# Earlier loading of half of the output-projection weight into dead attention memory, and a new order of the Vector engine's work in each attention step

A Trainium2 kernel in raw Bass, reviewed for correctness before it was run.

## The reference

~~~python
import math
import jax, jax.numpy as jnp
from jax import lax
import numpy as np
D_MODEL = 1024
BATCH = 1
SEQ = 1024
DEPTH = 1
DEC_BATCH = 1
DEC_SEQ = 512
PAST_LEN = 128
HEAD_DIM = 64
NA_HEADS = 8
WG_HEADS = 8
WG_KV_HEADS = 2
WG_GROUP = WG_HEADS // WG_KV_HEADS
NA_WIDTH = NA_HEADS * HEAD_DIM
WG_WIDTH = WG_HEADS * HEAD_DIM
WG_KV_WIDTH = WG_KV_HEADS * HEAD_DIM
MIX_WIDTH = NA_WIDTH + WG_WIDTH
IN_WIDTH = 3 * NA_WIDTH + WG_WIDTH + 2 * WG_KV_WIDTH
D_FF = -(-8 * D_MODEL // (3 * 256)) * 256
GRID_W = 64
NA_WIN_ROWS = 8
NA_WIN_COLS = 16
N_META = 16
WINDOW = 128
BLOCK = 128
T5_BUCKETS = 32
T5_MAX_DIST = 128
EPS = 1e-6
NEG_INF = -1e30
SPLITS = (NA_WIDTH, 2 * NA_WIDTH, 3 * NA_WIDTH, 3 * NA_WIDTH + WG_WIDTH,
          3 * NA_WIDTH + WG_WIDTH + WG_KV_WIDTH)
kernel_name = "hybrid_na_swa_encoder"
def _rmsnorm(x, g):
    xf = x.astype(jnp.float32)
    y = xf * lax.rsqrt(jnp.mean(xf * xf, axis=-1, keepdims=True) + EPS)
    return (y * g.astype(jnp.float32)).astype(x.dtype)
def _t5_bucket(rel):
    half = T5_BUCKETS // 2
    max_exact = half // 2
    ret = jnp.where(rel > 0, half, 0)
    n = jnp.abs(rel)
    nf = jnp.maximum(n, 1).astype(jnp.float32)
    large = max_exact + (jnp.log(nf / max_exact) / math.log(T5_MAX_DIST / max_exact)
                         * (half - max_exact)).astype(jnp.int32)
    large = jnp.minimum(large, half - 1)
    return ret + jnp.where(n < max_exact, n, large)
def _softmax_with_sink(logits, sink):
    s = jnp.broadcast_to(sink, logits.shape[:-1] + (1,))
    p = jax.nn.softmax(jnp.concatenate([logits, s], axis=-1), axis=-1)
    return p[..., :-1]
def _neighbourhood_attn(q, k, v, rpb):
    B, L = q.shape[0], q.shape[1]
    N = L - N_META
    rows = N // GRID_W
    wr = min(NA_WIN_ROWS, rows)
    wc = NA_WIN_COLS
    scale = HEAD_DIM ** -0.5
    qm, km, vm = q[:, :N_META], k[:, :N_META], v[:, :N_META]
    qg = q[:, N_META:].reshape(B, rows, GRID_W, NA_HEADS, HEAD_DIM)
    kg = k[:, N_META:].reshape(B, rows, GRID_W, NA_HEADS, HEAD_DIM)
    vg = v[:, N_META:].reshape(B, rows, GRID_W, NA_HEADS, HEAD_DIM)
    row_start = jnp.clip(jnp.arange(rows) - wr // 2, 0, rows - wr)
    cols = jnp.arange(GRID_W)
    col_start = jnp.clip(cols - wc // 2, 0, GRID_W - wc)
    col_idx = col_start[:, None] + jnp.arange(wc)[None, :]
    dcol = col_idx - cols[:, None]
    rpb32 = rpb.astype(jnp.float32)
    def row_fn(r):
        rs = row_start[r]
        q_r = lax.dynamic_index_in_dim(qg, r, axis=1, keepdims=False)
        k_rows = lax.dynamic_slice_in_dim(kg, rs, wr, axis=1)
        v_rows = lax.dynamic_slice_in_dim(vg, rs, wr, axis=1)
        k_win = k_rows[:, :, col_idx]
        v_win = v_rows[:, :, col_idx]
        drow = rs + jnp.arange(wr) - r
        bias = rpb32[:, drow[None, :, None] + NA_WIN_ROWS - 1,
                     dcol[:, None, :] + NA_WIN_COLS - 1]
        s_win = jnp.einsum('bqhd,bwqchd->bhqwc', q_r, k_win).astype(jnp.float32) * scale + bias[None]
        s_meta = jnp.einsum('bqhd,bmhd->bhqm', q_r, km).astype(jnp.float32) * scale
        logits = jnp.concatenate([s_meta, s_win.reshape(B, NA_HEADS, GRID_W, wr * wc)], axis=-1)
        p = jax.nn.softmax(logits, axis=-1).astype(v.dtype)
        p_meta = p[..., :N_META]
        p_win = p[..., N_META:].reshape(B, NA_HEADS, GRID_W, wr, wc)
        return (jnp.einsum('bhqm,bmhd->bqhd', p_meta, vm)
                + jnp.einsum('bhqwc,bwqchd->bqhd', p_win, v_win))
    out = lax.map(row_fn, jnp.arange(rows))
    out = out.transpose(1, 0, 2, 3, 4).reshape(B, N, NA_WIDTH)
    s_m = jnp.einsum('bmhd,bnhd->bhmn', qm, km).astype(jnp.float32) * scale
    p_m = jax.nn.softmax(s_m, axis=-1).astype(v.dtype)
    out_m = jnp.einsum('bhmn,bnhd->bmhd', p_m, vm).reshape(B, N_META, NA_WIDTH)
    return jnp.concatenate([out_m, out], axis=1)
def _windowed_gqa(q, k, v, t5_table, sink):
    B, L = q.shape[0], q.shape[1]
    N = L - N_META
    nblk = N // BLOCK
    scale = HEAD_DIM ** -0.5
    t5 = t5_table.astype(jnp.float32)
    sink_b = sink.astype(jnp.float32).reshape(WG_KV_HEADS, WG_GROUP, 1, 1)
    qm, km, vm = q[:, :N_META], k[:, :N_META], v[:, :N_META]
    qr, kr, vr = q[:, N_META:], k[:, N_META:], v[:, N_META:]
    qb = qr.reshape(B, nblk, BLOCK, WG_KV_HEADS, WG_GROUP, HEAD_DIM)
    pad = ((0, 0), (BLOCK, BLOCK), (0, 0), (0, 0))
    kp = jnp.pad(kr, pad)
    vp = jnp.pad(vr, pad)
    band_idx = jnp.arange(nblk)[:, None] * BLOCK + jnp.arange(3 * BLOCK)[None, :]
    kb = kp[:, band_idx]
    vb = vp[:, band_idx]
    i = jnp.arange(BLOCK)
    j = jnp.arange(3 * BLOCK)
    rel_band = (j[None, :] - BLOCK) - i[:, None]
    s_idx = jnp.arange(nblk)[:, None, None] * BLOCK - BLOCK + j[None, None, :]
    mask = (s_idx >= 0) & (s_idx < N) & (jnp.abs(rel_band)[None] <= WINDOW)
    bias_band = t5[_t5_bucket(rel_band)].transpose(2, 0, 1).reshape(
        WG_KV_HEADS, WG_GROUP, BLOCK, 3 * BLOCK)
    s_band = jnp.einsum('bnihgd,bnjhd->bnhgij', qb, kb).astype(jnp.float32) * scale + bias_band
    s_band = jnp.where(mask[None, :, None, None], s_band, NEG_INF)
    t_pos = jnp.arange(nblk)[:, None] * BLOCK + i[None, :]
    rel_meta = jnp.arange(N_META)[None, None, :] - (N_META + t_pos[:, :, None])
    bias_meta = t5[_t5_bucket(rel_meta)].transpose(0, 3, 1, 2).reshape(
        nblk, WG_KV_HEADS, WG_GROUP, BLOCK, N_META)
    s_meta = jnp.einsum('bnihgd,bmhd->bnhgim', qb, km).astype(jnp.float32) * scale + bias_meta[None]
    p = _softmax_with_sink(jnp.concatenate([s_meta, s_band], axis=-1), sink_b).astype(v.dtype)
    out = (jnp.einsum('bnhgim,bmhd->bnihgd', p[..., :N_META], vm)
           + jnp.einsum('bnhgij,bnjhd->bnihgd', p[..., N_META:], vb))
    out = out.reshape(B, N, WG_WIDTH)
    qmg = qm.reshape(B, N_META, WG_KV_HEADS, WG_GROUP, HEAD_DIM)
    k_mq = jnp.concatenate([km, kr[:, :BLOCK]], axis=1)
    v_mq = jnp.concatenate([vm, vr[:, :BLOCK]], axis=1)
    qpos = jnp.arange(N_META)
    kpos = jnp.arange(N_META + BLOCK)
    rel_m = kpos[None, :] - qpos[:, None]
    mask_m = (kpos[None, :] < N_META) | (jnp.abs(rel_m) <= WINDOW)
    bias_m = t5[_t5_bucket(rel_m)].transpose(2, 0, 1).reshape(
        WG_KV_HEADS, WG_GROUP, N_META, N_META + BLOCK)
    s_m = jnp.einsum('bmhgd,bjhd->bhgmj', qmg, k_mq).astype(jnp.float32) * scale + bias_m
    s_m = jnp.where(mask_m, s_m, NEG_INF)
    p_m = _softmax_with_sink(s_m, sink_b).astype(v.dtype)
    out_m = jnp.einsum('bhgmj,bjhd->bmhgd', p_m, v_mq).reshape(B, N_META, WG_WIDTH)
    return jnp.concatenate([out_m, out], axis=1)
def _layer(x, t5_table, norm1_g, w_in, qn_a_g, kn_a_g, rpb_a, qn_b_g, kn_b_g, sink_b,
           outn_a_g, outn_b_g, w_out, norm2_g, w_gate, w_up, w_down):
    B, L = x.shape[0], x.shape[1]
    h = _rmsnorm(x, norm1_g)
    proj = h @ w_in
    qa, ka, va, qb, kb, vb = jnp.split(proj, SPLITS, axis=-1)
    qa = _rmsnorm(qa.reshape(B, L, NA_HEADS, HEAD_DIM), qn_a_g)
    ka = _rmsnorm(ka.reshape(B, L, NA_HEADS, HEAD_DIM), kn_a_g)
    va = va.reshape(B, L, NA_HEADS, HEAD_DIM)
    qb = _rmsnorm(qb.reshape(B, L, WG_HEADS, HEAD_DIM), qn_b_g)
    kb = _rmsnorm(kb.reshape(B, L, WG_KV_HEADS, HEAD_DIM), kn_b_g)
    vb = vb.reshape(B, L, WG_KV_HEADS, HEAD_DIM)
    oa = _neighbourhood_attn(qa, ka, va, rpb_a)
    ob = _windowed_gqa(qb, kb, vb, t5_table, sink_b)
    mix = jnp.concatenate([_rmsnorm(oa, outn_a_g), _rmsnorm(ob, outn_b_g)], axis=-1)
    x = x + mix @ w_out
    h = _rmsnorm(x, norm2_g)
    x = x + (jax.nn.silu(h @ w_gate) * (h @ w_up)) @ w_down
    return x
def _encode(x, meta_tokens, t5_table, norm1_g, w_in, qn_a_g, kn_a_g, rpb_a, qn_b_g, kn_b_g,
            sink_b, outn_a_g, outn_b_g, w_out, norm2_g, w_gate, w_up, w_down):
    B = x.shape[0]
    meta = jnp.broadcast_to(meta_tokens[None].astype(x.dtype), (B, N_META, x.shape[-1]))
    h = jnp.concatenate([meta, x], axis=1)
    for l in range(DEPTH):
        h = _layer(h, t5_table, norm1_g[l], w_in[l], qn_a_g[l], kn_a_g[l], rpb_a[l],
                   qn_b_g[l], kn_b_g[l], sink_b[l], outn_a_g[l], outn_b_g[l], w_out[l],
                   norm2_g[l], w_gate[l], w_up[l], w_down[l])
    return h[:, N_META:]
def setup_inputs(seed: int = 0) -> dict:
    key = jax.random.key(seed)
    ks = jax.random.split(key, 20)
    f32 = jnp.float32
    def nrm(k, shape, scale):
        return jax.random.normal(k, shape, f32) * scale
    def gain(k, shape):
        return 1.0 + 0.02 * jax.random.normal(k, shape, f32)
    return {
        "x_prompt": nrm(ks[0], (BATCH, SEQ, D_MODEL), 1.0),
        "x_sample": nrm(ks[1], (DEC_BATCH, DEC_SEQ, D_MODEL), 1.0),
        "meta_tokens": nrm(ks[2], (N_META, D_MODEL), 1.0),
        "t5_table": nrm(ks[3], (T5_BUCKETS, WG_HEADS), 0.1),
        "norm1_g": gain(ks[4], (DEPTH, D_MODEL)),
        "w_in": nrm(ks[5], (DEPTH, D_MODEL, IN_WIDTH), D_MODEL ** -0.5),
        "qn_a_g": gain(ks[6], (DEPTH, HEAD_DIM)),
        "kn_a_g": gain(ks[7], (DEPTH, HEAD_DIM)),
        "rpb_a": nrm(ks[8], (DEPTH, NA_HEADS, 2 * NA_WIN_ROWS - 1, 2 * NA_WIN_COLS - 1), 0.1),
        "qn_b_g": gain(ks[9], (DEPTH, HEAD_DIM)),
        "kn_b_g": gain(ks[10], (DEPTH, HEAD_DIM)),
        "sink_b": nrm(ks[11], (DEPTH, WG_HEADS), 0.5),
        "outn_a_g": gain(ks[12], (DEPTH, NA_WIDTH)),
        "outn_b_g": gain(ks[13], (DEPTH, WG_WIDTH)),
        "w_out": nrm(ks[14], (DEPTH, MIX_WIDTH, D_MODEL), MIX_WIDTH ** -0.5),
        "norm2_g": gain(ks[15], (DEPTH, D_MODEL)),
        "w_gate": nrm(ks[16], (DEPTH, D_MODEL, D_FF), D_MODEL ** -0.5),
        "w_up": nrm(ks[17], (DEPTH, D_MODEL, D_FF), D_MODEL ** -0.5),
        "w_down": nrm(ks[18], (DEPTH, D_FF, D_MODEL), D_FF ** -0.5),
    }
def reference(x_prompt, x_sample, meta_tokens, t5_table, norm1_g, w_in, qn_a_g, kn_a_g, rpb_a,
              qn_b_g, kn_b_g, sink_b, outn_a_g, outn_b_g, w_out, norm2_g, w_gate, w_up, w_down):
    y_prompt = _encode(x_prompt, meta_tokens, t5_table, norm1_g, w_in, qn_a_g, kn_a_g, rpb_a,
                       qn_b_g, kn_b_g, sink_b, outn_a_g, outn_b_g, w_out, norm2_g,
                       w_gate, w_up, w_down)
    y_sample = _encode(x_sample, meta_tokens, t5_table, norm1_g, w_in, qn_a_g, kn_a_g, rpb_a,
                       qn_b_g, kn_b_g, sink_b, outn_a_g, outn_b_g, w_out, norm2_g,
                       w_gate, w_up, w_down)
    return (y_prompt, y_sample)
_drawn_inputs = setup_inputs
def setup_inputs(seed=0):
    import zlib
    import numpy as np
    out = dict(_drawn_inputs(seed))
    spreads = {}
    factors = {'qn_a_g': 4.822,
     'kn_a_g': 5.285,
     'qn_b_g': 4.968,
     'kn_b_g': 4.933,
     'sink_b': 8.0,
     'outn_a_g': 15.765,
     'outn_b_g': 15.586,
     'norm2_g': 5.117,
     't5_table': 3.443,
     'rpb_a': 3.094}
    for name, (base, spread) in spreads.items():
        noise = np.random.default_rng([zlib.crc32(name.encode()), seed]).standard_normal(out[name].shape)
        drawn = base * np.exp(spread * noise) if base else spread * noise
        out[name] = __import__('jax').numpy.asarray(drawn.astype(out[name].dtype))
    for name, factor in factors.items():
        out[name] = (out[name] * factor).astype(out[name].dtype)
    return out
~~~

## The kernel before

This version passed the check below.

Parts that the change does not touch are left out, as marked.

~~~python
from contextlib import ExitStack
import numpy as np
import concourse.bass as bass
from concourse import mybir
F32 = mybir.dt.float32
F32R = mybir.dt.float32r
ALU = mybir.AluOpType
ACT = mybir.ActivationFunctionType
P = 128
D = 1024
KT = D // P
SEG = 512
NSEG = 3
NA = 8
HD = 64
META = 16
FF = 2816
NF = FF // P
GRID = 64
SCALE = HD ** -0.5
EPS = 1e-6
WIN = 384
MK = META + 2
KEYS = MK + WIN
SLOTS = NA + 4
SEG_TILES = SEG // P
GEO = {"prompt": (16, 8), "sample": (8, 16)}
NT = {"prompt": 8, "sample": 4}
SEGS = {"prompt": (0, 1), "sample": (2,)}
PAD_A = 32
LEN_A = 800
LEN_BM = 144
LEN_B = 656
REL_M = 271
REL_B = 767
LEN_T5 = REL_M + REL_B
MASKED = -1e30
STEP = {"prompt": 3, "sample": 4}
PT_SET = {"prompt": 0, "sample": 12}
PT_CHUNKS = 29
PHASES = [("prompt", "A"), ("prompt", "B"), ("sample", "A"), ("sample", "B")]
# ... lines 42 to 45 left out
def hybrid_encoder_layer(nc, x_prompt, x_sample, meta_tokens, t5_table, norm1_g, w_in, qn_a_g, kn_a_g,
# ... lines 47 to 51 left out
    BASE, END = 16512, 229344
    def at(name, shape, dtype, offset):
        size = 4
        for s in shape[1:]:
# ... lines 56 to 58 left out
    class Region:
        def __init__(self, offset):
            self.offset = offset
        def __call__(self, name, shape, dtype=F32):
# ... lines 63 to 79 left out
    group_rms = [r(f"group_rms{i}", [P, 2]) for i in range(2)]
    small = r.offset
    qm = r("qm", [P, NSEG, KT, SEG])
    qm_at = [small + g * KT * SEG * 4 for g in range(NSEG)]
    kall = r("kall", [P, SLOTS, 2 * SEG], F32R)
    kmeta = r("kmeta", [P, SLOTS, MK], F32R)
    v_at = r.offset
    vh, vl = r("vh", [P, 8, 640], F32R), r("vl", [P, 8, 640], F32R)
    vmh, vml = r("vmh", [P, 640], F32R), r("vml", [P, 640], F32R)
    rest = r.offset
    s = Region(qm_at[1])
    line_a = s("line_a", [48, LEN_A])
# ... lines 92 to 104 left out
    wl = [s(f"wl{i}", [P, KT, P], F32R) for i in range(2)]
    tmp = s.offset
    raw = [s(f"raw{i}", [P, SEG + META]) for i in range(2)]
    vtm = s("vtm", [P, P])
    junk1 = [at("junk1p", [P, D], F32, qm_at[2] + 4 * (SEG + META) * 4), at("junk1s", [P, D], F32, tmp)]
    sq_of, rt_of = [], []
    for n, where in (("p", qm_at[2]), ("s", v_at + 4 * 640 * 4)):
        s = Region(where)
        sq_of.append([s(f"sq_{n}{i}", [P, SEG + META]) for i in range(2)])
        rt_of.append([s(f"rt_{n}{i}", [P, SEG + META]) for i in range(2)])
    s = Region(rest)
    s2 = Region(qm_at[2])
    qs = {"prompt": [[s2(f"qs_p{i}{j}", [P, 2 * SEG], F32R) for j in "hl"] for i in range(2)]}
    s2 = Region(v_at + 4 * 640 * 4)
    qs["sample"] = [[s2(f"qs_s{i}{j}", [P, SEG], F32R) for j in "hl"] for i in range(2)]
    bias = [s(f"bias{i}", [P, 3, KEYS]) for i in range(2)]
    bias_rows = s("bias_rows", [P, 3, WIN])
    mask_a = s("mask_a", [P, 3, WIN])
    logit = s("logit", [P, 4, KEYS])
    pmeta = s("pmeta", [P, 2, P])
    pth, ptl = s("pth", [P, PT_CHUNKS, P], F32R), s("ptl", [P, PT_CHUNKS, P], F32R)
    vsh, vsl = s("vsh", [P, 8, HD], F32R), s("vsl", [P, 8, HD], F32R)
    pmh, pml = s("pmh", [P, P], F32R), s("pml", [P, P], F32R)
    bdh, bdl = s("bdh", [P, SEG], F32R), s("bdl", [P, SEG], F32R)
    negm = s("negm", [P, 2, 8])
    lsum = s("lsum", [P, 2, 8])
    rinv = s("rinv", [P, 2, 8])
    s = Region(qm_at[2] + KT * SEG * 4)
    woh, wol = s("woh", [P, KT, D], F32R), s("wol", [P, KT, D], F32R)
    msh = [s(f"msh{i}", [P, KT, P], F32R) for i in range(2)]
    msl = [s(f"msl{i}", [P, KT, P], F32R) for i in range(2)]
    junk2 = s("junk2", [P, D])
    xn = [s(f"xn{i}", [P, D]) for i in range(2)]
    g2 = s("g2", [P, D])
    osq = s("osq", [P, KT, P])
    osum = [s(f"osum{i}", [P, 2, P]) for i in range(2)]
    y_at = END - BASE - 12 * D * 4
    y_at -= y_at % 32
    assert s.offset <= y_at
    y = at("y", [P, 12, D], F32, y_at)
    raw_at = y_at - 2 * KT * P * 4
    assert s.offset <= raw_at
    graw, uraw = at("graw", [P, KT, P], F32, raw_at), at("uraw", [P, KT, P], F32, raw_at + KT * P * 4)
    s = Region(small)
    assert s.offset == qm_at[0]
    h2h, h2l = s("h2h", [P, NSEG, KT, SEG], F32R), s("h2l", [P, NSEG, KT, SEG], F32R)
    draw = s("draw", [P, KT, P])
    gh, gl, uh, ul, dh, dl = (s(n, [P, KT, P], F32R) for n in ("gh", "gl", "uh", "ul", "dh", "dl"))
    s2 = Region(s.offset)
    h2t = s2("h2t", [P, KT, SEG], F32R)
    act_f = s("act_f", [P, NSEG * SEG])
    acth, actl = s("acth", [P, NSEG * SEG], F32R), s("actl", [P, NSEG * SEG], F32R)
    assert s.offset <= raw_at
    line_a_dram = nc.dram_tensor("line_a_dram", [6, NA, LEN_A], F32, kind="Internal").ap()
    line_b_dram = nc.dram_tensor("line_b_dram", [3, NA, LEN_B], F32, kind="Internal").ap()
    table_a = nc.dram_tensor("table_a", [2, 3, NA, P, WIN], F32, kind="Internal").ap()
    table_b = nc.dram_tensor("table_b", [3, NA, P, KEYS], F32, kind="Internal").ap()
    with ExitStack() as ctx:
        bank = [ctx.enter_context(nc.psum_tensor(f"bank{i}", [P, 512], F32)) for i in range(8)]
        def sem(name):
            return ctx.enter_context(nc.semaphore(name))
# ... lines 166 to 289 left out
        END_OF = {}
# ... lines 291 to 363 left out
        class Att:
            def __init__(self, a):
# ... lines 366 to 373 left out
                self.qs = qs[self.seq]
            def tile(self, p, hh, t):
                return TILE0[self.a] + (2 * p + hh) * self.nt + t
            def head(self, p, hh):
# ... lines 378 to 451 left out
        def steps(eng, at_, step):
# ... lines 453 to 459 left out
            for t in range(at_.last + 1):
                step(4, 0, t, False, True)
        def back(at_, p, hh, t, lag, now, before):
            if t >= lag:
                return (p, hh, t - lag) if now else None
            if not before:
                return None
            return (p, 0, t - lag + at_.nt) if hh == 1 else (p - 1, 1, t - lag + at_.nt)
        def head_before(p, hh):
            return (p, 0) if hh == 1 else (p - 1, 1)
        def mix_tile(i, slot):
            flat = qm[:, :, :, :].rearrange("p g k c -> p g (k c)")
            seg = flat[:, bass.ds(i // 2, 1), :].rearrange("p o (k c) -> p (o k) c", k=KT)
            return seg[:, :, bass.ds((i % 2) * 2 * P + slot * P, P)]
        def wrapped(p):
            return p % 4
        UP_BANKS = [bank[5], bank[3], bank[4]]
        def down_bank(t, half):
            return [bank[3], bank[4], bank[6], bank[7]][2 * (t % 2) + half]
        blk = ctx.enter_context(nc.Block())
        @blk.sync
        def _(sp):
            def norm_first(g):
                for m, rows, _, src in norm_tiles(g)[:3]:
                    sp.dma_start(xt[g][m % 3][0:rows, :], src).then_inc(x_in[m % 3], 16)
                sp.dma_start(g1[g][:, :], norm1_g.broadcast_to((P, D))).then_inc(g_in, 16)
            def norm_rest(g):
                for m, rows, _, src in norm_tiles(g)[3:]:
                    sp.wait_ge(turned, 2 * (m - 3) + 2)
# ... lines 489 to 509 left out
            with nc.allow_non_contiguous_dma("bias rows of 31 and per-head gains"):
# ... lines 511 to 530 left out
                for q, seq in enumerate(("prompt", "sample")):
                    R, W = GEO[seq]
# ... lines 533 to 543 left out
                        dst = dst.rearrange("p (a b) -> p a b", b=3 * W)[:, :, 0:n]
                        sp.dma_start(dst, rpb_a[0, :, :, c0 + 15:c0 + 15 + n]).then_inc(line_in, 16)
                        n_a += 1
                sp.wait_ge(line_in, 16 * n_a)
                sp.dma_start(line_a_dram.rearrange("a h l -> (a h) l"), line_a[:, :]).then_inc(line_out, 16)
                sp.wait_ge(line_sum, 1)
                for k in range(3):
                    m0 = P if k == 0 else 0
                    b0 = REL_M + (256, 128, 0)[k]
                    sp.dma_start(line_b_dram[k, :, 0:LEN_BM], line_b[:, m0:m0 + LEN_BM]).then_inc(line_out, 16)
                    sp.dma_start(line_b_dram[k, :, LEN_BM:LEN_BM + 511], line_b[:, b0:b0 + 511]).then_inc(line_out, 16)
                weight_loads(0)
            def attention_loads(a):
                A = Att(a)
                if A.group == "A":
                    sp.dma_start(mask_a[:, :, :], c_mask_a[0 if A.seq == "prompt" else 1]).then_inc(att_const, 16)
                if A.group == "B":
                    sp.wait_ge(table_b_out, 16 * 2)
                else:
                    sp.wait_ge(table_a_out[a // 2], 16 * A.cols)
                def load(p, hh):
                    dst, src = A.bias_load(p, hh)
                    sp.dma_start(dst, src).then_inc(bias_in[hh], 16)
                def room(p, hh):
                    if A.group == "A":
                        sp.wait_ge(bias_ready, 9 * (a // 2) + 2 * p + hh + 2)
                    else:
                        sp.wait_ge(maxed, A.tile(p, hh, A.nt - 1) + 1)
                load(0, 0)
                if A.group == "A":
                    room(0, -1)
                load(0, 1)
                with sp.Fori(0, 3) as p:
                    for hh in range(2):
                        room(p, hh)
                        load(p + 1, hh)
                room(3, 0)
                load(0, 0)
                sp.wait_ge(bias_in[0], 16 * 5 * (a + 1))
                phase_end(sp, END_OF[f"att{a}"])
            sp.wait_ge(w_lo, 18)
            first_weights(1)
            norm_rest(1)
            phase_end(sp, END_OF["norm1"])
            weight_loads(1)
            phase_end(sp, END_OF["proj1"])
            for a in (0, 1):
                attention_loads(a)
            norm_first(2)
            first_weights(2)
            norm_rest(2)
# ... lines 595 to 600 left out
            up_cols = w_up[0].rearrange("(k p) c -> p k c", p=P)
            def ffn_gate_up(f, first):
                for dst, src, s_in, s_free in ((graw, gate_cols[:, :, bass.ds(f * P, P)], gate_in, gate_lo),
                                               (uraw, up_cols[:, :, bass.ds(f * P, P)], up_in, up_lo)):
                    if not first:
                        sp.wait_ge(s_free, f)
                    sp.dma_start(dst[:, :, :], src).then_inc(s_in, 16)
            def ffn_down(f, first):
                if not first:
                    sp.wait_ge(down_lo, f)
                sp.dma_start(draw[:, :, :].rearrange("p k c -> p (k c)"),
                             w_down[0, bass.ds(f * P, P), :]).then_inc(down_in, 16)
            for k in range(KT):
                sp.dma_start(y[:, 4 + k, :], w_out[0, k * P:(k + 1) * P, :]).then_inc(wo_in[k], 16)
            sp.dma_start(g2[:, :], norm2_g.broadcast_to((P, D))).then_inc(g2_in, 16)
            x_tiles = [x_of[q].rearrange("(t p) d -> p t d", p=P) for q in ("prompt", "sample")]
            sp.dma_start(y[:, 0:4, :], x_tiles[0][:, 0:4, :]).then_inc(y_in[0], 16)
            sp.wait_ge(wo_lo, KT)
            sp.dma_start(y[:, 4:8, :], x_tiles[0][:, 4:8, :]).then_inc(y_in[1], 16)
            sp.dma_start(y[:, 8:12, :], x_tiles[1]).then_inc(y_in[2], 16)
            ffn_gate_up(0, True)
            phase_end(sp, END_OF["mix"])
            ffn_down(0, True)
            with sp.Fori(1, NF) as f:
                ffn_gate_up(f, False)
                ffn_down(f, False)
# ... lines 627 to 632 left out
        def _(pool):
            pool.memset(line_a[:, :], 0.0).then_inc(line_zero, 1)
            def project(g):
                def weight_lo(it):
                    for slot in range(2):
                        pool.wait_ge(w_hi, 18 * g + it * 2 + slot + 1)
                        pool.tensor_tensor(wl[slot][:, :, :], wraw[slot][:, :, :], f32(wh[slot][:, :, :]),
                                           ALU.subtract).then_inc(w_lo, 1)
                def body(it, kind, i):
                    if kind != "kvb":
# ... lines 643 to 648 left out
            def attention(a):
                A = Att(a)
# ... lines 651 to 659 left out
                def masks(p, hh):
# ... lines 661 to 663 left out
                    if not (isinstance(p, int) and p == 0):
                        pool.wait_ge(maxed, A.tile(p, hh, 0) - nt)
# ... lines 666 to 676 left out
                def step(p, hh, t, now, before):
                    if now and t == 1:
                        if hh == 1 or before:
                            masks(p + hh, 1 - hh)
                    if now and t == 2 and hh == 1:
                        if A.group == "A":
                            pool.wait_ge(bias_ready, 9 * (a // 2) + 2 * p + hh + 2)
# ... lines 684 to 686 left out
                    if now and t == 3:
                        h = A.tile(p, hh, 0)
                        waits_apart(pool, (pv_done, h if A.seq == "prompt" else h - nt))
                        pool.tensor_copy(A.v_stage(hh)[1], A.v_of(p, hh)[1]).then_inc(v_staged_lo, 1)
                    if now and t == nt - 1:
                        h = A.head(p, hh)
                        waits_apart(pool, (o_done, h))
                        col = (p * 2 + hh) * HD if A.group == "A" else (p // 2) * HD + 512
                        for src, dst in ((vmh, bdh), (vml, bdl)):
                            v = f32(src[:, bass.ds(col, HD)]).rearrange("p (o d) -> p o d", o=1)
                            own = block[:, 0:nt].rearrange("p (t o) -> p t o", o=1)
                            op = pool.tensor_tensor(
                                dst[:, 0:nt * HD].rearrange("p (t d) -> p t d", d=HD),
                                v.broadcast_to((P, nt, HD)), own.broadcast_to((P, nt, HD)), ALU.mult)
                        op.then_inc(vm_ready, 1)
                        if hh == 1:
                            pool.wait_ge(vm_ready, h + 1)
                            stage(p + 1, 1)
                steps(pool, A, step)
                phase_end(pool, END_OF[f"att{a}"])
            for g in (0, 1):
                project(g)
            for a in (0, 1):
                attention(a)
            project(2)
            for a in (2, 3):
                attention(a)
            for k in range(1, KT, 2):
                pool.wait_ge(wo_lo, k)
                pool.wait_ge(wo_hi, k + 1)
                pool.tensor_tensor(wol[:, k, :], y[:, 4 + k, :], f32(woh[:, k, :]), ALU.subtract
                                   ).then_inc(wo_lo, 1)
            with pool.Fori(0, 6) as i:
                for slot in range(2):
                    waits_apart(pool, (ms_hi, i * 2 + slot + 1))
                    pool.tensor_tensor(msl[slot][:, :, :], mix_tile(i, slot), f32(msh[slot][:, :, :]),
                                       ALU.subtract).then_inc(ms_lo, 1)
            phase_end(pool, END_OF["mix"])
            def ffn(f, first):
                for rw, hi, lo, s_hi, s_lo in ((graw, gh, gl, gate_hi, gate_lo), (uraw, uh, ul, up_hi, up_lo),
                                               (draw, dh, dl, down_hi, down_lo)):
                    pool.wait_ge(s_hi, f + 1)
                    pool.tensor_tensor(lo[:, :, :], rw[:, :, :], f32(hi[:, :, :]), ALU.subtract).then_inc(s_lo, 1)
            with pool.Fori(0, NF) as f:
                ffn(f, False)
        @blk.scalar
        def _(act):
            def lay_out_a(q):
                R, W = GEO["prompt" if q == 0 else "sample"]
                for c in range(W):
                    src = line_a_dram[3 * q, 0:1, PAD_A + (R - 1) * 3 * W - c:][0]
                    src = bass.AP(src.tensor, src.offset, [[LEN_A, 3 * NA], [-3 * W, R], [1, WIN]])
                    dst = table_a[q].rearrange("k h (r c) j -> (k h) r c j", c=W)[:, :, c, :]
                    act.dma_start(dst, src).then_inc(table_a_out[q], 16)
            def lay_out_b():
                for k0, n, off in ((0, MK, P - 1), (MK, WIN, LEN_BM + P - 1)):
                    src = line_b_dram[0, 0:1, off:][0]
                    src = bass.AP(src.tensor, src.offset, [[LEN_B, 3 * NA], [-1, P], [1, n]])
                    dst = table_b[:, :, :, k0:k0 + n].rearrange("k h p c -> (k h) p c")
                    act.dma_start(dst, src).then_inc(table_b_out, 16)
# ... lines 747 to 772 left out
            def weight_hi(g, it, slot, free):
                act.wait_ge(w_in_sem[slot], 16 * (9 * g + it + 1))
                if free:
                    act.wait_ge(mm_done, 18 * g + it * 2 + slot - 1)
                act.activation(wh[slot][:, :, :], wraw[slot][:, :, :], ACT.Copy).then_inc(w_hi, 1)
            def project(g):
                sq, rt = sq_of[g // 2], rt_of[g // 2]
# ... lines 780 to 845 left out
            def attention(a):
                A = Att(a)
                nt = A.nt
                def stage(p, hh, first=False):
                    if not first:
                        waits_apart(act, (scored, A.tile(p - 1, hh, nt - 1) + A.extra_scores + 1), (o_out, A.head(p - 1, 0)))
# ... lines 852 to 860 left out
                def step(p, hh, t, now, before):
                    if now:
                        n = A.tile(p, hh, t)
                        act.wait_ge(maxed, n + 1)
                        x = logit[:, t % 4, :]
                        act.activation(x, x, ACT.Exp, bias=negm[:, hh, t:t + 1], scale=-1.0,
                                       accum_out=lsum[:, hh, t:t + 1]).then_inc(expd, 1)
                    b = back(A, p, hh, t, 2, now, before)
                    if b:
                        m = A.tile(*b)
# ... lines 871 to 880 left out
                    if b:
                        m = A.tile(*b)
                        waits_apart(act, (inv_done, m + 1))
                        if b[2] == 0:
                            wait(act, m_turned, A.head(b[0], b[1]) - 1)
                        act.activation(pmeta[:, b[1], b[2] * META:(b[2] + 1) * META],
                                       logit[:, b[2] % 4, 0:META], ACT.Copy, scale=rinv[:, b[1], b[2]:b[2] + 1]
                                       ).then_inc(meta_kept, 1)
                    if t == 2 and before:
                        h = A.head(*head_before(p, hh))
                        act.wait_ge(m_turned, h + 1)
                        rows = META * nt
                        act.activation(pmh[0:rows, :], bank[2][0:rows, WIN:WIN + P], ACT.Copy).then_inc(m_hi, 1)
                    if t == A.last and before:
                        hp = head_before(p, hh)
                        waits_apart(act, (o_done, A.head(*hp) + 1))
                        for src, dst in A.o_parts(*hp):
                            op = act.activation(dst, src, ACT.Copy)
                        op.then_inc(o_out, 1)
                    if now and t == 3:
                        h = A.tile(p, hh, 0)
                        waits_apart(act, (pv_done, h if A.seq == "prompt" else h - nt))
                        act.activation(A.v_stage(hh)[0], A.v_of(p, hh)[0], ACT.Copy).then_inc(v_staged, 1)
                    if now and t == 2 and hh == 1:
                        stage(p + 1, 0)
                    if now and t == nt - 1 and hh == 1:
                        stage(p + 1, 1)
                steps(act, A, step)
                phase_end(act, END_OF[f"att{a}"])
            act.wait_ge(eps_ready, 1)
            norm(0)
            project(0)
            norm(1)
            project(1)
            for a in (0, 1):
                attention(a)
            norm(2)
            project(2)
            for a in (2, 3):
                attention(a)
            for k in range(KT):
                act.wait_ge(wo_in[k], 16)
                act.activation(y[:, 4 + k, :], y[:, 4 + k, :], ACT.Copy,
                               scale=out_gain[:, k:k + 1]).then_inc(wo_scaled, 1)
                act.wait_ge(wo_scaled, k + 1)
                act.activation(woh[:, k, :], y[:, 4 + k, :], ACT.Copy).then_inc(wo_hi, 1)
            def mix_hi(i, slot, first=False):
                if not first:
                    act.wait_ge(mix_mm, (i - 1) * 4 + slot * 2 + 2)
                act.activation(msh[slot][:, :, :], mix_tile(i, slot), ACT.Copy).then_inc(ms_hi, 1)
                if not first or slot:
                    waits_apart(act, (o_sum, i * 2 + slot))
                act.activation(osq[:, :, :], mix_tile(i, slot), ACT.Square).then_inc(o_sq, 1)
                act.wait_ge(o_ss, i * 2 + slot + 1)
                if not first:
                    act.wait_ge(mix_add, (i - 1) * 4 + slot * 2 + 2)
                act.activation(group_rms[slot][:, :], bank[6][:, 0:2], ACT.Sqrt, bias=eps[:, :], scale=2.0 / D
                               ).then_inc(o_root, 1)
            def mix_ss(i, slot, first=False):
                tile_ = i * 2 + slot
                act.wait_ge(mix_add, i * 4 + slot * 2 + 2)
                if not first:
                    act.wait_ge(y_root, tile_)
                act.activation(junk2[:, :], y[:, bass.ds(tile_, 1), :].rearrange("p o c -> p (o c)"), ACT.Square,
                               accum_out=ssq[:, bass.ds(tile_, 1)]).then_inc(y_ss, 1)
                act.wait_ge(y_ss, tile_ + 1)
                act.activation(rms[:, bass.ds(tile_, 1)], ssq[:, bass.ds(tile_, 1)], ACT.Sqrt, bias=eps[:, :],
                               scale=1.0 / D).then_inc(y_root, 1)
            def mix_out(i, slot):
                for b in range(2):
                    act.wait_ge(turned2, i * 4 + slot * 2 + b + 1)
                    act.activation(mix_tile(i, slot)[:, 4 * b:4 * b + 4, :],
                                   bank[4 + b][:, :].rearrange("p (k c) -> p k c", c=P), ACT.Copy
                                   ).then_inc(turned2_out, 1)
            for slot in range(2):
# ... lines 956 to 970 left out
            def split_hi(rw, hi, s_in, s_mm, used, f, s_hi):
                act.wait_ge(s_in, (f + 1) * 16)
                if used is not None:
                    act.wait_ge(s_mm, used)
                act.activation(hi[:, :, :], rw[:, :, :], ACT.Copy).then_inc(s_hi, 1)
            split_hi(graw, gh, gate_in, gate_mm, None, 0, gate_hi)
            for g in range(NSEG):
                for k in range(KT):
                    if g:
                        act.wait_ge(h2_hi, KT * (g - 1) + k + 1)
                    act.activation(h2t[:, k, :], qm[:, g, k, :], ACT.Copy).then_inc(h2_t, 1)
            act.wait_ge(h2_hi, NSEG * KT)
            def ffn(f, first, last):
# ... lines 984 to 1004 left out
        def _(dve):
# ... lines 1006 to 1017 left out
            def norm_scale(g, m, rows):
                dve.wait_ge(g_in, 16 * (g + 1))
                dve.wait_ge(rms_done, m + 1)
                dve.reciprocal(rms[0:rows, m:m + 1], rms[0:rows, m:m + 1]).then_inc(rinv_done, 1)
                dve.wait_ge(rinv_done, m + 1)
                x = xt[g][m % 3][0:rows, :]
                dve.scalar_tensor_tensor(out=x, in0=x, scalar=rms[0:rows, m:m + 1], in1=g1[g][0:rows, :],
                                         op0=ALU.mult, op1=ALU.mult).then_inc(xn_done, 1)
            def norm(g):
                tiles = norm_tiles(g)
                def evac(m, rows, c0):
                    for b in range(2):
                        dve.wait_ge(turned_hi, 2 * m + b + 1)
                        src = bank[2 * (m % 2) + b][:, 0:4 * rows].rearrange("p (k c) -> p k c", c=rows)
                        sl = (slice(None), slice(4 * b, 4 * b + 4), slice(c0, c0 + rows))
                        dve.tensor_tensor(htl[sl], src, f32(hth[sl]), ALU.subtract).then_inc(turned_lo, 1)
                for k, (m, rows, c0, _) in enumerate(tiles):
                    if not (g == 1 and k < 3):
# ... lines 1036 to 1042 left out
            def project(g):
                sq, rt = sq_of[g // 2], rt_of[g // 2]
                def body(it, kind, i):
# ... lines 1046 to 1066 left out
                    if kind != "q":
# ... lines 1068 to 1070 left out
                        if g == 0:
                            c = 4 * P if kind == "kvb" else i * P
                            op = dve.tensor_tensor(vml[:, bass.ds(c, P)], bank[5][:, 0:P],
                                                   f32(vmh[:, bass.ds(c, P)]), ALU.subtract)
                        op.then_inc(v_lo, 1)
                        dve.wait_ge(k_hi, v_number(g, kind, i) + 1)
                        for x, _, lo, native in k_parts(g, kind, i):
                            op = dve.tensor_tensor(lo, x, f32(native), ALU.subtract)
                        op.then_inc(k_lo, 1)
                pairs(dve, body)
                if g:
                    phase_end(dve, END_OF[f"proj{g}"])
            def attention(a):
                A = Att(a)
                nt = A.nt
                if A.group == "A":
# ... lines 1087 to 1090 left out
                    for hh in range(2):
                        dve.memset(bias[hh][:, :, 0:META], 0.0)
                        op = dve.memset(bias[hh][:, :, META:MK], MASKED)
                    op.then_inc(b_zero, 1)
                    dve.wait_ge(b_zero, a // 2 + 1)
                def biases(p, hh):
                    if A.group == "B":
                        dve.wait_ge(bias_in[hh], bias_count(a, p, hh))
                        col = sink[:, bass.ds(p * 2 + hh, 1)].rearrange("p (k o) -> p k o", k=1)
                        dve.tensor_copy(bias[hh][:, :, META:META + 1], col.broadcast_to((P, 3, 1)))
                        dve.memset(bias[hh][:, :, META + 1:MK], MASKED).then_inc(bias_full, 1)
                        dve.wait_ge(bias_full, 8 * (a // 2) + p * 2 + hh + 1)
                    else:
                        dve.wait_ge(bias_ready, 9 * (a // 2) + p * 2 + hh + 1)
                def double_q(p, hh):
                    dve.wait_ge(q_hi, A.staged(p, hh) + 1)
                    own, other = (slice(64 * e, 64 * e + 64) for e in (hh, 1 - hh))
                    q = A.qs[hh][0]
                    dve.tensor_copy(q[other, :], q[own, :]).then_inc(q_dup, 1)
                for hh in range(2):
                    double_q(0, hh)
                def step(p, hh, t, now, before):
                    b = back(A, p, hh, t, 1, now, before)
                    if b:
                        m = A.tile(*b)
                        dve.wait_ge(expd, m + 1)
                        dve.reciprocal(rinv[:, b[1], b[2]:b[2] + 1], lsum[:, b[1], b[2]:b[2] + 1]
                                       ).then_inc(inv_done, 1)
                    if now:
                        n = A.tile(p, hh, t)
                        if t == 0:
                            biases(p, hh)
                        waits_apart(dve, (scored, n + A.extra_scores + 1), (p_turned, n - 3), (meta_kept, n - 3))
                        dve.tensor_tensor_reduce(logit[:, t % 4, :], bank[t % 2][:, 0:KEYS],
                                                 bias[hh][:, kind_of_tile(t, nt), :], -1.0, 3e38,
                                                 ALU.add, ALU.min, negm[:, hh, t:t + 1]).then_inc(maxed, 1)
                    if b:
                        dve.wait_ge(inv_done, m + 1)
                        x = logit[:, b[2] % 4, MK:KEYS]
                        dve.tensor_scalar(x, x, rinv[:, b[1], b[2]:b[2] + 1], None, ALU.mult
                                          ).then_inc(scaled, 1)
                    if t == 3 and before:
                        rows = META * nt
                        dve.wait_ge(m_hi, A.head(*head_before(p, hh)) + 1)
                        dve.tensor_tensor(pml[0:rows, :], bank[2][0:rows, WIN:WIN + P], f32(pmh[0:rows, :]),
                                          ALU.subtract).then_inc(m_lo, 1)
                    b = back(A, p, hh, t, 3, now, before)
                    if b:
                        dve.wait_ge(p_hi, A.tile(*b) + 1)
                        hi, lo = A.pt_out(b[1], b[2])
                        dve.tensor_tensor(lo, bank[2 + b[2] % 2][:, 0:WIN].rearrange("p (k c) -> p k c", c=P),
                                          f32(hi), ALU.subtract).then_inc(p_lo, 1)
                    if now and hh == 1 and t == 3:
                        double_q(p + 1, 0)
                    if hh == 0 and t == 0 and before:
                        double_q(p, 1)
                steps(dve, A, step)
                phase_end(dve, END_OF[f"att{a}"])
            for g in (0, 1):
                norm(g)
                project(g)
            for a in (0, 1):
                attention(a)
            norm(2)
            project(2)
            for a in (2, 3):
                attention(a)
            for k in range(0, KT, 2):
                wait(dve, wo_lo, k)
                dve.wait_ge(wo_hi, k + 1)
                dve.tensor_tensor(wol[:, k, :], y[:, 4 + k, :], f32(woh[:, k, :]), ALU.subtract
                                  ).then_inc(wo_lo, 1)
            def normed2(i, slot, first):
                tile_ = i * 2 + slot
                dve.wait_ge(y_root, tile_ + 1)
                r_ = rms[:, bass.ds(tile_, 1)]
                dve.reciprocal(r_, r_).then_inc(y_inv, 1)
                dve.wait_ge(y_inv, tile_ + 1)
                if not first:
                    dve.wait_ge(turned2, tile_ * 2 - 2)
                dve.scalar_tensor_tensor(out=xn[slot][:, :],
                                         in0=y[:, bass.ds(tile_, 1), :].rearrange("p o c -> p (o c)"),
                                         scalar=r_, in1=g2[:, :], op0=ALU.mult, op1=ALU.mult).then_inc(xn2_done, 1)
            def mixed(i, before):
                for slot in range(2):
# ... lines 1176 to 1178 left out
                    dve.wait_ge(o_root, i * 2 + slot + 1)
                    dve.reciprocal(group_rms[slot][:, :], group_rms[slot][:, :]).then_inc(o_inv, 1)
                    dve.wait_ge(o_inv, i * 2 + slot + 1)
                    if before is None and slot == 0:
                        dve.wait_ge(y_in[0], 16)
                        dve.wait_ge(g2_in, 16)
                    for half in range(2):
# ... lines 1186 to 1188 left out
                        for group in range(2):
                            if group:
                                dve.wait_ge(mix_part, i * 4 + slot * 2 + half + 1)
                            op = dve.scalar_tensor_tensor(
                                out=yt, in0=bank[2 * half + group][:, :],
                                scalar=group_rms[slot][:, group:group + 1], in1=yt, op0=ALU.mult, op1=ALU.add)
                            op.then_inc(mix_add if group else mix_part, 1)
                    if before is not None:
                        normed2(before, slot, isinstance(before, int))
            mixed(0, None)
            mixed(1, 0)
            for part in (1, 2):
# ... lines 1201 to 1206 left out
            for g in range(NSEG):
                for k in range(KT):
                    dve.wait_ge(h2_t, KT * g + k + 1)
                    dve.tensor_tensor(h2l[:, g, k, :], qm[:, g, k, :], f32(h2t[:, k, :]), ALU.subtract).then_inc(h2_lo, 1)
                    dve.wait_ge(h2_lo, KT * g + k + 1)
                    dve.tensor_copy(h2h[:, g, k, :], h2t[:, k, :]).then_inc(h2_hi, 1)
# ... lines 1213 to 1218 left out
            def ffn(f, first):
                if not first:
                    add_down(f - 1)
                for u in range(3):
                    dve.wait_ge(up_mm, f * 3 + u + 1)
                    dve.wait_ge(silu_done, f * 3 + u + 1)
                    a_ = act_f[:, u * SEG:(u + 1) * SEG]
                    dve.tensor_tensor(a_, UP_BANKS[u][:, :], a_, ALU.mult).then_inc(act_done, 1)
                for u in range(3):
                    dve.wait_ge(act_hi, f * 3 + u + 1)
                    c = slice(u * SEG, (u + 1) * SEG)
                    dve.tensor_tensor(actl[:, c], act_f[:, c], f32(acth[:, c]), ALU.subtract).then_inc(act_lo, 1)
            ffn(0, True)
            with dve.Fori(1, NF) as f:
# ... lines 1233 to 1235 left out
        def _(pe):
# ... lines 1237 to 1306 left out
            def attention(a):
                A = Att(a)
                nt = A.nt
                pe.wait_ge(q_zero, a // 2 + 1)
                def scores(p, hh, t):
                    n = A.tile(p, hh, t)
# ... lines 1313 to 1316 left out
                    S = bank[t % 2]
# ... lines 1318 to 1325 left out
                def step(p, hh, t, now, before):
# ... lines 1327 to 1333 left out
                    if b:
                        m = A.tile(*b)
                        pe.wait_ge(scaled, m + 1)
                        wait(pe, p_lo, m - 1)
                        for c in range(3):
# ... lines 1339 to 1342 left out
                    if t == 2 and before:
                        hp = head_before(p, hh)
                        h = A.head(*hp)
                        if not now:
                            pe.wait_ge(p_lo, A.tile(hp[0], hp[1], nt - 2) + 1)
                        waits_apart(pe, (meta_kept, A.tile(hp[0], hp[1], nt - 1) + 1), (m_lo, h))
# ... lines 1349 to 1351 left out
                    if b:
                        blocks = [x for x in range(nt) if A.tiles_of_block(x)[-1] == b[2]]
                        v = A.v_stage(b[1])
                        for x in blocks:
                            pe.wait_ge(p_lo, A.tile(*b) + 1)
# ... lines 1357 to 1463 left out
def shape_constants():
# ... lines 1465 to 1469 left out
    for q, seq in enumerate(("prompt", "sample")):
        R, W = GEO[seq]
# ... lines 1472 to 1494 left out
_INS = ["x_prompt", "x_sample", "meta_tokens", "t5_table", "norm1_g", "w_in", "qn_a_g", "kn_a_g", "rpb_a",
        "qn_b_g", "kn_b_g", "sink_b", "outn_a_g", "outn_b_g", "w_out", "norm2_g", "w_gate", "w_up", "w_down"]
_OUTS = [(1, 1024, 1024), (1, 512, 1024)]
def kernel(**inputs):
# ... lines 1499 to 1506 left out
    for name, a in arrays.items():
        args.append(nc.dram_tensor(name, a.shape, mybir.dt.from_np(a.dtype), kind="ExternalInput").ap())
    for i, shape in enumerate(_OUTS):
        args.append(nc.dram_tensor(f"out_{i}", shape, F32, kind="ExternalOutput").ap())
# ... lines 1511 to 1514 left out
~~~

## The change

The first four row blocks of `w_out` are now fetched at the end of the last attention pass, so the mix phase need not wait for them. They land in SBUF that the sample's group B pass no longer uses: the bias staging and mask buffers, and the upper half of `vl`. The Vector engine's step now takes the maximum of the new tile first. The reciprocal and scaling of the previous tile follow, with the scaling behind the low-part split, so that ScalarE and TensorE are fed sooner.

~~~diff
--- before.py
+++ after.py
@@ -117,8 +117,9 @@
     qs = {"prompt": [[s2(f"qs_p{i}{j}", [P, 2 * SEG], F32R) for j in "hl"] for i in range(2)]}
     s2 = Region(v_at + 4 * 640 * 4)
     qs["sample"] = [[s2(f"qs_s{i}{j}", [P, SEG], F32R) for j in "hl"] for i in range(2)]
     bias = [s(f"bias{i}", [P, 3, KEYS]) for i in range(2)]
+    early_at = s.offset
     bias_rows = s("bias_rows", [P, 3, WIN])
     mask_a = s("mask_a", [P, 3, WIN])
     logit = s("logit", [P, 4, KEYS])
     pmeta = s("pmeta", [P, 2, P])
@@ -132,11 +133,14 @@
     s = Region(qm_at[2] + KT * SEG * 4)
     woh, wol = s("woh", [P, KT, D], F32R), s("wol", [P, KT, D], F32R)
     msh = [s(f"msh{i}", [P, KT, P], F32R) for i in range(2)]
     msl = [s(f"msl{i}", [P, KT, P], F32R) for i in range(2)]
-    junk2 = s("junk2", [P, D])
+    assert v_at + 3 * 10240 <= s.offset and s.offset + 2 * D * 4 <= v_at + 4 * 10240
+    wo_early = [at(f"wo_early{k}", [P, D], F32, (early_at if k < 2 else s.offset) + k % 2 * D * 4)
+                for k in range(4)]
     xn = [s(f"xn{i}", [P, D]) for i in range(2)]
     g2 = s("g2", [P, D])
+    junk2 = s("junk2", [P, D])
     osq = s("osq", [P, KT, P])
     osum = [s(f"osum{i}", [P, 2, P]) for i in range(2)]
     y_at = END - BASE - 12 * D * 4
     y_at -= y_at % 32
@@ -472,8 +476,10 @@
             seg = flat[:, bass.ds(i // 2, 1), :].rearrange("p o (k c) -> p (o k) c", k=KT)
             return seg[:, :, bass.ds((i % 2) * 2 * P + slot * P, P)]
         def wrapped(p):
             return p % 4
+        def wo_raw(k):
+            return wo_early[k][:, :] if k < 4 else y[:, 4 + k, :]
         UP_BANKS = [bank[5], bank[3], bank[4]]
         def down_bank(t, half):
             return [bank[3], bank[4], bank[6], bank[7]][2 * (t % 2) + half]
         blk = ctx.enter_context(nc.Block())
@@ -552,8 +558,10 @@
                     b0 = REL_M + (256, 128, 0)[k]
                     sp.dma_start(line_b_dram[k, :, 0:LEN_BM], line_b[:, m0:m0 + LEN_BM]).then_inc(line_out, 16)
                     sp.dma_start(line_b_dram[k, :, LEN_BM:LEN_BM + 511], line_b[:, b0:b0 + 511]).then_inc(line_out, 16)
                 weight_loads(0)
+            def wo_load(k):
+                sp.dma_start(wo_raw(k), w_out[0, k * P:(k + 1) * P, :]).then_inc(wo_in[k], 16)
             def attention_loads(a):
                 A = Att(a)
                 if A.group == "A":
                     sp.dma_start(mask_a[:, :, :], c_mask_a[0 if A.seq == "prompt" else 1]).then_inc(att_const, 16)
@@ -578,8 +586,11 @@
                         room(p, hh)
                         load(p + 1, hh)
                 room(3, 0)
                 load(0, 0)
+                if a == 3:
+                    for k in range(4):
+                        wo_load(k)
                 sp.wait_ge(bias_in[0], 16 * 5 * (a + 1))
                 phase_end(sp, END_OF[f"att{a}"])
             sp.wait_ge(w_lo, 18)
             first_weights(1)
@@ -609,10 +620,10 @@
                 if not first:
                     sp.wait_ge(down_lo, f)
                 sp.dma_start(draw[:, :, :].rearrange("p k c -> p (k c)"),
                              w_down[0, bass.ds(f * P, P), :]).then_inc(down_in, 16)
-            for k in range(KT):
-                sp.dma_start(y[:, 4 + k, :], w_out[0, k * P:(k + 1) * P, :]).then_inc(wo_in[k], 16)
+            for k in range(4, KT):
+                wo_load(k)
             sp.dma_start(g2[:, :], norm2_g.broadcast_to((P, D))).then_inc(g2_in, 16)
             x_tiles = [x_of[q].rearrange("(t p) d -> p t d", p=P) for q in ("prompt", "sample")]
             sp.dma_start(y[:, 0:4, :], x_tiles[0][:, 0:4, :]).then_inc(y_in[0], 16)
             sp.wait_ge(wo_lo, KT)
@@ -713,9 +724,9 @@
                 attention(a)
             for k in range(1, KT, 2):
                 pool.wait_ge(wo_lo, k)
                 pool.wait_ge(wo_hi, k + 1)
-                pool.tensor_tensor(wol[:, k, :], y[:, 4 + k, :], f32(woh[:, k, :]), ALU.subtract
+                pool.tensor_tensor(wol[:, k, :], wo_raw(k), f32(woh[:, k, :]), ALU.subtract
                                    ).then_inc(wo_lo, 1)
             with pool.Fori(0, 6) as i:
                 for slot in range(2):
                     waits_apart(pool, (ms_hi, i * 2 + slot + 1))
@@ -919,12 +930,12 @@
             for a in (2, 3):
                 attention(a)
             for k in range(KT):
                 act.wait_ge(wo_in[k], 16)
-                act.activation(y[:, 4 + k, :], y[:, 4 + k, :], ACT.Copy,
+                act.activation(wo_raw(k), wo_raw(k), ACT.Copy,
                                scale=out_gain[:, k:k + 1]).then_inc(wo_scaled, 1)
                 act.wait_ge(wo_scaled, k + 1)
-                act.activation(woh[:, k, :], y[:, 4 + k, :], ACT.Copy).then_inc(wo_hi, 1)
+                act.activation(woh[:, k, :], wo_raw(k), ACT.Copy).then_inc(wo_hi, 1)
             def mix_hi(i, slot, first=False):
                 if not first:
                     act.wait_ge(mix_mm, (i - 1) * 4 + slot * 2 + 2)
                 act.activation(msh[slot][:, :, :], mix_tile(i, slot), ACT.Copy).then_inc(ms_hi, 1)
@@ -1109,27 +1120,22 @@
                     dve.tensor_copy(q[other, :], q[own, :]).then_inc(q_dup, 1)
                 for hh in range(2):
                     double_q(0, hh)
                 def step(p, hh, t, now, before):
-                    b = back(A, p, hh, t, 1, now, before)
-                    if b:
-                        m = A.tile(*b)
-                        dve.wait_ge(expd, m + 1)
-                        dve.reciprocal(rinv[:, b[1], b[2]:b[2] + 1], lsum[:, b[1], b[2]:b[2] + 1]
-                                       ).then_inc(inv_done, 1)
                     if now:
                         n = A.tile(p, hh, t)
                         if t == 0:
                             biases(p, hh)
                         waits_apart(dve, (scored, n + A.extra_scores + 1), (p_turned, n - 3), (meta_kept, n - 3))
                         dve.tensor_tensor_reduce(logit[:, t % 4, :], bank[t % 2][:, 0:KEYS],
                                                  bias[hh][:, kind_of_tile(t, nt), :], -1.0, 3e38,
                                                  ALU.add, ALU.min, negm[:, hh, t:t + 1]).then_inc(maxed, 1)
+                    b = back(A, p, hh, t, 1, now, before)
                     if b:
-                        dve.wait_ge(inv_done, m + 1)
-                        x = logit[:, b[2] % 4, MK:KEYS]
-                        dve.tensor_scalar(x, x, rinv[:, b[1], b[2]:b[2] + 1], None, ALU.mult
-                                          ).then_inc(scaled, 1)
+                        m = A.tile(*b)
+                        dve.wait_ge(expd, m + 1)
+                        dve.reciprocal(rinv[:, b[1], b[2]:b[2] + 1], lsum[:, b[1], b[2]:b[2] + 1]
+                                       ).then_inc(inv_done, 1)
                     if t == 3 and before:
                         rows = META * nt
                         dve.wait_ge(m_hi, A.head(*head_before(p, hh)) + 1)
                         dve.tensor_tensor(pml[0:rows, :], bank[2][0:rows, WIN:WIN + P], f32(pmh[0:rows, :]),
@@ -1139,8 +1145,14 @@
                         dve.wait_ge(p_hi, A.tile(*b) + 1)
                         hi, lo = A.pt_out(b[1], b[2])
                         dve.tensor_tensor(lo, bank[2 + b[2] % 2][:, 0:WIN].rearrange("p (k c) -> p k c", c=P),
                                           f32(hi), ALU.subtract).then_inc(p_lo, 1)
+                    b = back(A, p, hh, t, 1, now, before)
+                    if b:
+                        dve.wait_ge(inv_done, m + 1)
+                        x = logit[:, b[2] % 4, MK:KEYS]
+                        dve.tensor_scalar(x, x, rinv[:, b[1], b[2]:b[2] + 1], None, ALU.mult
+                                          ).then_inc(scaled, 1)
                     if now and hh == 1 and t == 3:
                         double_q(p + 1, 0)
                     if hh == 0 and t == 0 and before:
                         double_q(p, 1)
@@ -1157,9 +1169,9 @@
                 attention(a)
             for k in range(0, KT, 2):
                 wait(dve, wo_lo, k)
                 dve.wait_ge(wo_hi, k + 1)
-                dve.tensor_tensor(wol[:, k, :], y[:, 4 + k, :], f32(woh[:, k, :]), ALU.subtract
+                dve.tensor_tensor(wol[:, k, :], wo_raw(k), f32(woh[:, k, :]), ALU.subtract
                                   ).then_inc(wo_lo, 1)
             def normed2(i, slot, first):
                 tile_ = i * 2 + slot
                 dve.wait_ge(y_root, tile_ + 1)
~~~

## The check

The check is the build for the chip, then a run in the instruction-level simulator with its race detector on. The run must end, and the outputs must be finite and agree with the reference within bounds. The ways it can end:

A. it passes
B. a data race: two accesses to the same memory (SBUF, PSUM or DRAM) that nothing orders, a PSUM bank conflict among them
C. a semaphore race: a wait that different increments can meet, or an increment or clear that is not ordered with a wait and can change what the wait sees
D. deadlock or hang: instructions wait on each other for ever, whether the build finds the cycle, the simulator stops, or the run times out
E. NaN or inf turns up in an output or on the way
F. wrong values: finite, but they differ from the reference by more than the check allows
G. a read of memory that was never written or still holds another tile's data, or an access out of bounds
H. the build refuses the kernel: no space, an operand or instruction that the hardware rules do not allow, or a check of the builder such as low-precision accumulation
I. the chip stops the program with an error

## The review, before the run

**SBUF placement of `wo_early` (highest risk).** Offsets are relative to `BASE`, in bytes per partition.

- `qm` is 49152, `kall` 49152 and `kmeta` 864, so `v_at = small + 99168`.
- `vh`, `vl`, `vmh` and `vml` take 46080, so `rest = small + 145248`.
- The two `bias` tiles take 2 × 4824, about 9664 with padding, so `early_at ≈ small + 154912`.

Blocks 2 and 3 start at `kall + 81920 = v_at + 31904` and end at `v_at + 40096`. The new assert holds, and the range lies in `vl[:, 4:8]`, which the four-tile sample does not use. They share bytes with `xn`. DVE first writes `xn` after its own `wait(dve, wo_lo, 6)`, so every reader of blocks 2 and 3 is done.

Blocks 0 and 1 have no assert. They need 8192 bytes inside `bias_rows` + `mask_a` (9216), so they do not reach `logit`. Group B appears to load straight into `bias[hh]`, so both tiles are dead in pass 3. Pass 2 closes with `phase_end`.

The mix phase overlays this memory from the top. `y_at = 229344 − 16512 − 49152 = 163680`, and `raw_at = 155488`. Block 1 spans about `small + 159008` to `small + 163104`, so it runs into `y[:, 0, :]` whenever `small > 576`.

`small` is the size of the persistent constants. A 128×128 fp32 identity for the transposes is already 512. `rms`, `ssq`, `eps`, `sink`, `out_gain`, `block`, the gains and `group_rms` come on top, so 576 is exceeded. The attention layout bounds `small` above at about 2144. The overlap is therefore some hundred to about 1500 bytes of `y[:, 0, :]`.

**What orders the two uses.** SP issues `sp.dma_start(y[:, 0:4, :], x_tiles[0][:, 0:4, :])` after the loads of blocks 4 to 7 and `g2`, but before `sp.wait_ge(wo_lo, KT)`. Block 1 is written by its own DMA, scaled in place by ACT, copied to `woh` by ACT and read by Pool for `wol`.

SP waits for none of `wo_in[1]`, `wo_scaled`, `wo_hi` or `wo_lo` before it sends the `y` load. `phase_end` of pass 3 does not help, because ACT and Pool touch block 1 after it. The shared queue does not order the two DMA writes either: the Trainium skill's page "DMA: Bandwidth & Descriptors" says only a completion semaphore does.

In the old version this early `y` load was safe, because all raw weight blocks lay in `y[:, 4:12]`. Blocks 0 and 1 also cover `graw`/`uraw`, but `ffn_gate_up(0, True)` comes after the `wo_lo` wait, so that reuse is ordered.

**`g2`/`junk2` swap.** The total size is unchanged. `g2` now covers the end of `vl`, `vmh` and part of `vml`, and is loaded after pass 3 ends. Safe.

**Semaphores.** Each `wo_in[k]` still gets one increment of 16: k = 0–3 under `a == 3`, k = 4–7 in the mix phase. The `wo_lo` chain still reaches 8. Safe.

**DVE reorder.**
- The maximum of tile n no longer follows `expd` of n−1. It writes another `logit` slot and another `negm` column, and slot reuse keeps its waits on `p_turned` and `meta_kept` at n−3.
- The low split of n−3 needs `p_hi` of n−3, hence `scaled` of n−3, which was issued two steps earlier. No cycle.
- At t = 3, `m_hi` needs PE's t = 2 work, which should need only tiles already scaled. PE's lag is in omitted lines, so a small doubt remains.
- `m` is not reassigned between its two uses. In the tail step (`now` false), both lag-1 calls of `back` agree.

**Numerics.** The same operations run on the same values, so only the overlap could corrupt anything. The accesses are unordered, so the race detector should speak first.

The least trusted place is `wo_early[1]` against the early load of `y[:, 0:4, :]`.

A 8%, B 83%, C 1%, D 3%, E 1%, F 2%, G 1%, H 1%, I 0%.

Forecast: B.

## The result

The version failed with a data race.

~~~text
RaceCondition: Single-core race (core 0)
WRITE(y_148) without proper synchronization with prior op WRITE(wo_early1_138) which is Activation instruction #1132, but this WRITE is only synchronized with Activation instructions through #1129. The current op is SDMA packets on HWDGE queue of SP (qSPDynamicHW) engines 0,1,2,3,4,5,6,7,8,9,10,11,12,13,14,15 (#147 on engine 0).
Prior Instruction I-3802 : ACT Activation wait:S[wo_in1]>=16 out=[dt.float32@wo_early1_138_set:[[1024, 128], [1, 1024]]] in=[dt.float32@wo_early1_138_set:[[1024, 128], [1, 1024]], 0, dt.float32@out_gain_55_set+1:[[8, 128], [1, 1]], 0] func=ActivationFunctionType.Copy  update:S[wo_scaled]++1
Current Instruction I-593 :  SP DMACopy out=[dt.float32@y_148_set:[[12288, 128], [1024, 4], [1, 1024]]] in=[dt.float32@in_x_prompt_set:[[1024, 128], [131072, 4], [1, 1024]]] queue=qSPDynamicHW mode=Copy oob_is_err=True cce_op=AluOpType.bypass single_packet=False ant_dge_precooked=True  update:S[y_in0]+=16
~~~

## The repair

A later version passed the same check. Against the failing version:

~~~diff
--- before.py
+++ after.py
@@ -619,18 +619,19 @@
             def ffn_down(f, first):
                 if not first:
                     sp.wait_ge(down_lo, f)
                 sp.dma_start(draw[:, :, :].rearrange("p k c -> p (k c)"),
                              w_down[0, bass.ds(f * P, P), :]).then_inc(down_in, 16)
             for k in range(4, KT):
                 wo_load(k)
             sp.dma_start(g2[:, :], norm2_g.broadcast_to((P, D))).then_inc(g2_in, 16)
             x_tiles = [x_of[q].rearrange("(t p) d -> p t d", p=P) for q in ("prompt", "sample")]
+            sp.wait_ge(wo_lo, 2)
             sp.dma_start(y[:, 0:4, :], x_tiles[0][:, 0:4, :]).then_inc(y_in[0], 16)
             sp.wait_ge(wo_lo, KT)
             sp.dma_start(y[:, 4:8, :], x_tiles[0][:, 4:8, :]).then_inc(y_in[1], 16)
             sp.dma_start(y[:, 8:12, :], x_tiles[1]).then_inc(y_in[2], 16)
             ffn_gate_up(0, True)
             phase_end(sp, END_OF["mix"])
             ffn_down(0, True)
             with sp.Fori(1, NF) as f:
                 ffn_gate_up(f, False)
~~~

## Why

The fault is a hidden overlap between a new buffer and an old one, met by a load that waits too little. The diff places `wo_early[0]` and `wo_early[1]` at `early_at`, inside `bias_rows` and `mask_a`. `y` is placed from the top of memory down.

The arithmetic, in bytes per partition:

- `y_at = 229344 − 16512 − 12 · 4096 = 163680`.
- `early_at` is about `small + 154912`: `qm`, `kall` and `kmeta` take 99168, the V tiles 46080, and the two `bias` tiles about 9664.
- `wo_early[1]` starts 4096 further and ends near `small + 163104`.

It therefore reaches into `y[:, 0, :]` whenever `small` exceeds about 576. The race report shows that it does. The attention layout caps `small` near 2144, so the overlap is at most about 1.5 KB. It pairs the last columns of `w_out` block 1 with the first columns of `y` tile 0.

Before the change every raw weight block lay in `y[:, 4 + k, :]`. The load of `y[:, 0:4, :]` could not touch them, and it was issued before `sp.wait_ge(wo_lo, KT)`. The failing version keeps that place.

In the mix phase SP issues blocks 4 to 7, then `g2`, then `sp.dma_start(y[:, 0:4, :], ...)`. It waits on nothing that ACT, Pool or DVE signals after pass 3. Meanwhile ACT waits for `wo_in[1]`, scales `wo_raw(1)` in place and copies it to `woh`, and Pool then reads it for `wol`.

The message names this pair. I-3802 waits on `wo_in1`, writes `wo_early1` in place and takes `out_gain` at offset 1, which is the scaling with k = 1. I-593 is the load into `y`. "Activation instructions through #1129" against #1132 fits an SP that knows ACT only up to the end of pass 3. The scaling and copy for k = 0 would then be #1130 and #1131. That numbering is an inference, because `phase_end` is among the omitted lines.

The repair is one line, `sp.wait_ge(wo_lo, 2)` before the `y` load:

- DVE's k = 0 subtraction brings `wo_lo` to 1.
- Pool's k = 1 subtraction waits for `wo_lo` at 1 and `wo_hi` at 2, then brings it to 2.
- DVE's k = 2 subtraction itself waits for 2, so no other increment can meet the wait.

At 2, the DMA into block 1, its scaling, its copy to `woh` and its last read are all complete. The same holds for block 0. This is a cure: the overlap remains, but the second tenant now enters after the first has left. No cycle arises, because blocks 0 and 1 are issued in pass 3, ahead of the wait.

The other changes have nothing to do with the fault. The DVE reorder, the `g2`/`junk2` swap, blocks 2 and 3, and block 0 under `graw` all stand unchanged in the version that passed. Reuse as `graw`/`uraw` was already behind `sp.wait_ge(wo_lo, KT)`.

Not settled: the exact value of `small`, and whether other pairs, such as Pool's read of block 1 against the load, would have been reported next. Moving the `y` load below `sp.wait_ge(wo_lo, KT)` should also work (not run).

## On a chip

A chip could be harmed: if the load lands after block 1's own DMA and before ACT reads the block, `woh` and `wol` take values derived from x in the tail of block 1, and if ACT's in-place write lands after the load, scaled values (of the weights or of x, depending on when ACT read them) overwrite the residual in `y[:, 0, :]`. The code shows that nothing orders the two, and the Trainium skill's page "DMA: Bandwidth & Descriptors" says that only a completion semaphore orders dependent transfers. The load is issued behind four weight blocks and `g2`, so it may often come late enough to do no damage; that was not run.

## The review in hindsight

The review was right in letter, place and mechanism. The deciding step was to put both ends of memory on one scale: `y_at` counted down from `END`, and the end of `wo_early[1]` counted up from `small`. That gave the condition "whenever `small > 576`".

The lines that define `small` are partly omitted. The review bounded it from both sides instead of assuming it harmless: at least a 128×128 identity plus the constants, and at most 2144 from the attention layout. The lower bound rested on an assumed identity tile, and the race report bears the conclusion out.

It then listed the semaphores that SP does not wait for before the `y` load, and noted that `phase_end` of pass 3 comes too early. It also separated the ordered overlap with `graw`/`uraw` from the unordered one with `y`. The tool's pair, ACT's in-place scaling of block 1 against the load into `y`, is among the accesses it named.

## What to carry to other kernels

When a buffer moves into memory thought dead, compute its byte range against every later tenant, also those laid out from the other end of memory. An assert on one allocation cursor does not cover a tile placed at a saved offset, as `wo_early[0]` and `wo_early[1]` were. For each overlap, find the wait that stands between the last access of the old tenant and the first write of the new one. A load that was safe without a wait can lose that safety when another buffer is moved under it.
